# A change to a kernel

A Trainium2 kernel in Tile. Each change is traced through the code before it is run; then its result is given, and at the end why.

## The inputs

From the reference program:

~~~python
D_MODEL = 1024
BATCH = 1
SEQ = 1024
DEPTH = 1
N_HEADS = 8
HEAD_DIM = 64
ATTN_WIDTH = N_HEADS * HEAD_DIM
IDX_HEADS = 8
IDX_DIM = 64
TOPK_MAX = 256
Q_BLOCK = 128
CONV_CH = 512
CONV_WIDTH = 31
D_FF = -(-8 * D_MODEL // (3 * 256)) * 256
N_MOD = 6
EPS = 1e-6
kernel_name = "hybrid_dsa_conformer_gated_block"
_drawn_inputs = setup_inputs
def setup_inputs(seed: int = 0) -> dict:
    key = jax.random.key(seed)
    ks = jax.random.split(key, 20)
    n_in = sum(_in_split_sizes())
    def nrm(k, shape, fan_in, gain=1.0):
        return jax.random.normal(k, shape, jnp.float32) * (gain * fan_in ** -0.5)
    def gain_vec(k, shape):
        return 1.0 + 0.02 * jax.random.normal(k, shape, jnp.float32)
    def small(k, shape):
        return 0.02 * jax.random.normal(k, shape, jnp.float32)
    return {
        "x": jax.random.normal(ks[0], (BATCH, SEQ, D_MODEL), jnp.float32),
        "c": jax.random.normal(ks[1], (BATCH, D_MODEL), jnp.float32),
        "norm_mix_g": gain_vec(ks[2], (DEPTH, D_MODEL)),
        "w_in": nrm(ks[3], (DEPTH, D_MODEL, n_in), D_MODEL),
        "w_dw": nrm(ks[4], (DEPTH, CONV_WIDTH, 1, CONV_CH), CONV_WIDTH),
        "b_dw": small(ks[5], (DEPTH, CONV_CH)),
        "conv_ln_g": gain_vec(ks[6], (DEPTH, CONV_CH)),
        "conv_ln_b": small(ks[7], (DEPTH, CONV_CH)),
        "w_attn_proj": nrm(ks[8], (DEPTH, ATTN_WIDTH, D_MODEL), ATTN_WIDTH),
        "w_conv_proj": nrm(ks[9], (DEPTH, CONV_CH, D_MODEL), CONV_CH),
        "w_out": nrm(ks[10], (DEPTH, D_MODEL, D_MODEL), D_MODEL),
        "norm_ffn_g": gain_vec(ks[11], (DEPTH, D_MODEL)),
        "w_ffn_in": nrm(ks[12], (DEPTH, D_MODEL, 2 * D_FF), D_MODEL),
        "w_ffn_out": nrm(ks[13], (DEPTH, D_FF, D_MODEL), D_FF),
        "w_ada": nrm(ks[14], (DEPTH, D_MODEL, N_MOD * D_MODEL), D_MODEL, 0.5),
        "b_ada": small(ks[15], (DEPTH, N_MOD * D_MODEL)),
        "norm_final_g": gain_vec(ks[16], (D_MODEL,)),
    }
def setup_inputs(seed=0):
    import zlib
    import numpy as np
    out = dict(_drawn_inputs(seed))
    spreads = {}
    factors = {'norm_mix_g': 5.052,
     'b_dw': 8.0,
     'conv_ln_g': 24.801,
     'conv_ln_b': 25.67,
     'norm_ffn_g': 8.0,
     'norm_final_g': 8.029}
    for name, (base, spread) in spreads.items():
        noise = np.random.default_rng([zlib.crc32(name.encode()), seed]).standard_normal(out[name].shape)
        drawn = base * np.exp(spread * noise) if base else spread * noise
        out[name] = __import__('jax').numpy.asarray(drawn.astype(out[name].dtype))
    for name, factor in factors.items():
        out[name] = (out[name] * factor).astype(out[name].dtype)
    return out
~~~

## The kernel

This version passes the check below. Parts that the changes do not touch are left out, as marked.

~~~python
import itertools
import numpy as np
from collections import deque
from contextlib import ExitStack
import concourse.bass as bass
import concourse.tile as tile
from concourse import mybir
from concourse.masks import make_identity
from concourse._compat import with_exitstack
# ... lines 10 to 15 stand in the diff
DRAM = bass.MemoryType.DRAM
P = 128
S = 1024
D = 1024
KC = 8
NH = 8
TB = 8
DFF = 2816
NF = DFF // P
CW = 31
EPS = 1e-6
BIG = 1.0e30
TOPK = 256
RSQRT_MAGIC = float(0x5F3759DF)
C_Q, C_K, C_V, C_QI, C_KI = 0, 512, 1024, 1536, 2048
C_UA, C_UG, C_GA, C_GB = 2120, 2632, 3144, 4168
@with_exitstack
def block_kernel(ctx, tc, x, c, norm_mix_g, w_in, w_dw, b_dw, conv_ln_g, conv_ln_b, w_attn_proj,
                 w_conv_proj, w_out, norm_ffn_g, w_ffn_in, w_ffn_out, w_ada, b_ada, norm_final_g, out):
    nc = tc.nc
    v_ = nc.vector
    s_ = nc.scalar
    g_ = nc.gpsimd
    x = x[0]
    out = out[0]
    w_in = w_in[0]
    w_ffn_in = w_ffn_in[0]
    w_ffn_out = w_ffn_out[0]
    w_ada = w_ada[0]
    w_ap = w_attn_proj[0]
    w_cp = w_conv_proj[0]
    w_o = w_out[0]
    uid = [0]
    def nm(base):
        uid[0] += 1
        return f"{base}_{uid[0]}"
    cpool = ctx.enter_context(tc.tile_pool(name="cpool", bufs=1))
    wpool = ctx.enter_context(tc.tile_pool(name="wpool", bufs=2))
    hpool = ctx.enter_context(tc.tile_pool(name="hpool", bufs=2))
    ps1 = ctx.enter_context(tc.tile_pool(name="ps1", bufs=2, space=PSUM))
    dpool = ctx.enter_context(tc.tile_pool(name="dpool", bufs=1, space=DRAM))
    def pool(stack, name, side="left"):
        return stack.enter_context(tc.tile_pool(name=name, bufs=1, side=side, reuse_waits="tile"))
    def cst(shape, name, dt=F32):
        return cpool.tile(shape, dt, name=name, tag=name)
    def H(name):
        return hpool.tile([P, KC, 2, 512], F32R, name=nm(name), tag="H")
    def pj():
        return ps1.tile([P, 512], F32, name=nm("pj"), tag="pj", bufs=2)
    def pt():
        return ps1.tile([P, 512], F32, name=nm("pt"), tag="pt", bufs=2)
    def pv():
        return ps1.tile([P, 512], F32, name=nm("pv"), tag="pv", bufs=1)
    def qk():
        return ps1.tile([P, 512], F32, name=nm("qk"), tag="qk", bufs=3)
    def dram(name, shape):
        return dpool.tile(list(shape), F32, name=name, tag=name)
    ident = cst([P, P], "ident")
    make_identity(nc, ident)
    ones = cst([P, 1], "ones")
    g_.memset(ones, 1.0)
    def rsqrt(dst, src, n, scale):
        v = cpool.tile([P, n], F32, name=nm("rv"), tag=f"rv{n}", bufs=2)
        hv = cpool.tile([P, n], F32, name=nm("rh"), tag=f"rh{n}", bufs=2)
        tmp = cpool.tile([P, n], F32, name=nm("rs"), tag=f"rs{n}", bufs=2)
        v_.tensor_scalar(v, src, scale, EPS, op0=ALU.mult, op1=ALU.add)
        v_.tensor_scalar(dst.bitcast(I32), v.bitcast(I32), 1, None, op0=ALU.logical_shift_right)
        v_.tensor_scalar(hv, src, -0.5 * scale, -0.5 * EPS, op0=ALU.mult, op1=ALU.add)
        v_.tensor_scalar(dst.bitcast(I32), dst.bitcast(I32), -1.0, RSQRT_MAGIC, op0=ALU.mult, op1=ALU.add)
        for _ in range(3):
            if n == 1:
                v_.scalar_tensor_tensor(tmp, dst, hv, dst, op0=ALU.mult, op1=ALU.mult)
            else:
                v_.tensor_tensor(tmp, hv, dst, op=ALU.mult)
                v_.tensor_tensor(tmp, tmp, dst, op=ALU.mult)
            v_.scalar_tensor_tensor(dst, tmp, 1.5, dst, op0=ALU.add, op1=ALU.mult)
    def after(ins, prev):
        tc.add_manual_dep(ins.ins, prev.ins.name,
                          mybir.DependencyInfo(mybir.DependencyClass.NoSync, mybir.DependencyReason.DATA),
                          reason="order")
    lo_eng = [g_]
    def split_w(st, view, places=None, eng=None):
        hi, lo = places or [wpool.tile([P, 1024], F32R, name=nm(t), tag=t, bufs=2) for t in ("wh", "wl")]
# ... lines 99 to 101 left out
    def load_wcols(w, n0, m=P, nk=KC, places=None, st=None, eng=None):
        if st is None:
            st = wpool.tile([P, 1024], F32, name=nm("ws"), tag="ws", bufs=2)
# ... lines 105 to 124 left out
    cols = cst([P, nrow], "cols")
    dwc = cst([P, CW * 4], "dwc")
# ... lines 127 to 133 left out
    v_.tensor_scalar(ln_half, ln_half, 0.5, None, op0=ALU.mult)
# ... lines 135 to 137 left out
    cact = cst([P, KC], "cact")
    c_col = cols[:, off["c"] : off["c"] + KC]
    s_.activation(cact, c_col, AF.Tanh, scale=0.5)
    v_.scalar_tensor_tensor(cact, cact, 1.0, c_col, op0=ALU.add, op1=ALU.mult)
    v_.tensor_scalar(cact, cact, 0.5, None, op0=ALU.mult)
    mods = cst([P, 48], "mods")
    def norm_tiles(xt, junk):
        n = len(xt)
        ss = cpool.tile([P, n], F32, name=nm("ss"), tag=f"ss{n}", bufs=2)
        rst = cpool.tile([P, n], F32, name=nm("rst"), tag=f"rst{n}", bufs=2)
        for i, t in enumerate(xt):
            s_.activation(junk(i), t, AF.Square, accum_out=ss[:, i : i + 1])
        rsqrt(rst, ss, n, 1.0 / D)
        return rst
    def c_wide(pl):
        t = pl.tile([P, KC, 32], F32, name=nm("c32"), tag="c32", bufs=1)
        g_.memset(t, 0.0)
# ... lines 155 to 158 left out
    sG = cst([P, KC], "sG")
    first_w = []
    with tc.tile_pool(name="start", bufs=1) as st_pool:
        xs, pieces = [], []
        def T(name, tag, bufs, shape=(P, 1024)):
            return st_pool.tile(list(shape), F32, name=nm(name), tag=tag, bufs=bufs)
# ... lines 165 to 200 left out
        def prep_mod(q4):
# ... lines 202 to 215 left out
            ks = slice(2 * q4, 2 * q4 + 2)
# ... lines 217 to 238 left out
            prep_mod(q4)
            prep_h(q4, 0)
            prep_h(q4, 1)
            if q4:
                mm_first(2 * q4 - 2)
                mm_first(2 * q4 - 1)
        mm_first(6)
        mm_first(7)
    def hview(tiles, half, k):
        d = tiles[half][:, k] if not isinstance(tiles[half], list) else tiles[half][k]
        if isinstance(d, tuple):
            return d
        return d[:, 0, :], d[:, 1, :]
    def mm_block(w, rhs, evac, m=P, nk=KC, halves=(0, 1), bank=pj):
        wh, wl = w
        for half in halves:
            p_ = bank()
            for k in range(nk):
                hh, hl = hview(rhs, half, k)
                nc.tensor.matmul(p_[:m], wh[:, k, :], hh, start=(k == 0), stop=False)
                nc.tensor.matmul(p_[:m], wh[:, k, :], hl, start=False, stop=False)
                nc.tensor.matmul(p_[:m], wl[:, k, :], hh, start=False, stop=(k == nk - 1))
            evac(half, p_)
    def mm_steps(load, rhs, evac, m=P, nk=KC, side=0):
        wh, wl = load()
        for half in range(2):
            p_ = pj()
            for k in range(nk):
                hh, hl = hview(rhs, half, k)
                nc.tensor.matmul(p_[:m], wh[:, k, :], hh, start=(k == 0), stop=False)
                nc.tensor.matmul(p_[:m], wh[:, k, :], hl, start=False, stop=False)
                nc.tensor.matmul(p_[:m], wl[:, k, :], hh, start=False, stop=(k == nk - 1))
                if k == nk - 1:
                    evac(half, p_)
                yield
        run_side(side)
    def proj(n0, evac, m=P, side=0, places=None):
        return mm_steps(lambda: load_wcols(w_in, n0, m, places=places), h0, evac, m, side=side)
    fillq = deque()
    owed = [0.0]
    soon = []
    def step():
        if next(fillq[0], fillq) is fillq:
            fillq.popleft()
            return False
        for e in list(soon):
            e[0] -= 1
            if e[0] == 0:
                soon.remove(e)
                e[1]()
        return True
    def fill(n):
        owed[0] += n
        while owed[0] >= 1.0 and fillq:
            if step():
                owed[0] -= 1.0
        if not fillq:
            owed[0] = 0.0
    def drain(gen=None):
        while fillq and (gen is None or gen in fillq):
            step()
        while soon:
            soon.pop(0)[1]()
    def cyc(fs):
        i = 0
        while True:
            yield fs[i % len(fs)]()
            i += 1
    def hs(half):
        return slice(half * 512, half * 512 + 512)
    tstack, astack = ExitStack(), ExitStack()
    tpool = pool(tstack, "tpool")
    c32 = c_wide(tpool)
    apool = pool(astack, "apool", "right")
    def QT(name, shape=(P, 1024), dt=F32R):
        return tpool.tile(list(shape), dt, name=nm(name), tag="qt", bufs=12)
    def HT(name, tag, bufs):
        return tpool.tile([P, 512], F32, name=nm(name), tag=tag, bufs=bufs)
    PCOLS = {2: 768, 3: 512, 4: 640, 5: 768, 6: 896, 7: 1024}
    def PB(name, tb):
# ... lines 319 to 325 stand in the diff
        return dwc[:, j * 4 + cc : j * 4 + cc + 1]
    rows_d = {seg: dram(f"modrow{seg}", (KC, P)) for seg in (2, 5)}
    def rest_mod():
        for a in (2, 4):
            pm = pv()
            def load(k):
                ts = [AT("mst", t, (P, 1024), bufs=2 if t == "PT" else 1) for t in (("PT", "o"), ("PT", "cz"))[k % 2]]
                for i, t in enumerate(ts):
                    nc.sync.dma_start(t, w_ada[k * P : (k + 1) * P, (a + i) * D : (a + i + 1) * D])
                return ts
            ahead = [load(0), load(1)]
            yield
            yield
            for k in range(KC):
                ts = ahead.pop(0)
                for j in range(4):
                    nc.tensor.matmul(pm[32 * j : 32 * j + 32, :], c32[:, k, :], ts[j // 2][:, hs(j % 2)],
                                     start=(k == 0), stop=(k == KC - 1))
                if k + 2 < KC:
                    ahead.append(load(k + 2))
                yield
            r_ = HT("mr", "sg", 3)
            s_.activation(r_, pm, AF.Copy)
            yield
            pc = pt()
            for n in range(4):
                nc.tensor.transpose(pc[:, n * P : (n + 1) * P], r_[:, n * P : (n + 1) * P], ident)
            ms = slice(a * 8, a * 8 + 16)
            four = lambda t, o: t[:, o : o + 16].rearrange("p (j n) -> p j n", j=4)
            v_.tensor_tensor(four(mods, a * 8), pc.rearrange("p (n j z) -> p j n z", n=4, j=4)[:, :, :, 0],
                             four(cols, off["b_ada"] + a * 8), op=ALU.add)
            yield
        mrows.extend(rows_d)
    def mod_rows():
        for seg in mrows:
            pm = pt()
            nc.tensor.transpose(pm[:KC, :P], mods[:, seg * 8 : seg * 8 + 8], ident)
            r_ = HT("mrow", "sg", 3)[:KC, :P]
            s_.activation(r_, pm[:KC, :P], AF.Copy, scale=0.5 if seg == 2 else 1.0)
            nc.scalar.dma_start(rows_d[seg], r_)
    mrows = []
    def conv_pool(cc, z, y, lo, hi, prs, prev):
        after(g_.tensor_scalar(y[:, lo:hi], z[:, lo:hi], tap(cc, CW - 1), col("b_dw", cc), op0=ALU.mult, op1=ALU.add),
              prev)
        yield
        for sft in range(1, CW):
            a = max(lo, sft)
            pr = prs(sft)
            g_.tensor_scalar(pr[:, : hi - a], z[:, a - sft : hi - sft], tap(cc, CW - 1 - sft), 0.0,
                             op0=ALU.mult, op1=ALU.add)
            g_.tensor_tensor(y[:, a:hi], y[:, a:hi], pr[:, : hi - a], op=ALU.add)
            yield
        nc.sync.dma_start(y_d[cc][:, lo:hi], y[:, lo:hi])
        yield
    rest = rest_mod()
    def side_work():
        yield from rest
    sides = [side_work()]
    def run_side(n):
        for _ in range(n):
            next(sides[0], None)
    y_d = [dram(f"y{i}", (P, S)) for i in range(4)]
    z_d = [dram(f"z{i}", (P, S)) for i in range(4)]
    zs = []
    for cc in range(4):
        sg = [HT("usig", "sg", 3) for _ in range(2)]
        z = QT("z", dt=F32)
        def evac_g(half, p_):
            s_.activation(sg[half], p_, AF.Tanh, scale=0.5)
        def evac_a(half, p_):
            v_.scalar_tensor_tensor(z[:, hs(half)], sg[half], 1.0, p_, op0=ALU.add, op1=ALU.mult)
        if cc == 0:
            w_next = load_wcols(w_in, C_UG + P, places=[QT("wq") for _ in range(2)])
            for ev, pp in zip((evac_g, evac_a), first_p):
                for half in range(2):
                    ev(half, pp[half])
        else:
            for n0, ev in ((C_UG, evac_g), (C_UA, evac_a)):
                if cc == 1 and n0 == C_UG:
                    fillq.append(mm_steps(lambda: w_next, h0, ev, side=SU))
                else:
                    places = [QT("wq") for _ in range(2)] if cc == 1 else None
# ... lines 408 to 412 left out
    def conv_tiles(cc):
        z, y = AT("cz", "cz", (P, 1024)), AT("cy", "cy", (P, 1024))
        nc.sync.dma_start(z, z_d[cc])
        return z, y
    def dconv(cc, z, y, end=S, prev=None):
        first = v_.tensor_scalar(y[:, :end], z[:, :end], tap(cc, CW - 1), col("b_dw", cc), op0=ALU.mult, op1=ALU.add)
        if prev is not None:
            after(first, prev)
# ... lines 421 to 427 left out
    KHH = QT("KHH")
    KLL = QT("KLL")
    wiT = QT("wiT", (8, 1024), F32)
# ... lines 431 to 439 left out
    wi = cst([P, TB, 8], "wi")
    fillq.append(proj(C_KI, evac_ki, m=72, side=1))
    drain()
    def stack_q(half, p_, r, q, scale):
        sl = hs(half)
        o = 64 - r
        s_.activation(q[r : r + 64, sl], p_[r : r + 64, :], AF.Copy, scale=scale)
        v_.scalar_tensor_tensor(q[o : o + 64, sl], p_[r : r + 64, :], scale, q[r : r + 64, sl].bitcast(F32),
                                op0=ALU.mult, op1=ALU.subtract)
    def parts(L):
        return [(0, L)] if L <= 512 else [(0, L // 2), (L // 2, L)]
# ... lines 451 to 457 left out
    def proj_qi(jb):
        QSI[jb] = qs = [QT("QSI") for _ in range(2)]
# ... lines 460 to 464 left out
    sgb_d = [dram(f"sgb{i}", (P, S)) for i in range(KC)]
    o_d = [dram(f"o{i}", (P, S)) for i in range(4)]
    q_d = [dram(f"q{i}", (P, S)) for i in range(KC)]
    def gate(n0, dst, side=0):
        def evac(half, p_):
            sg = HT("gsig", "sg", 3)
            s_.activation(sg, p_, AF.Tanh, scale=0.5)
            nc.scalar.dma_start(dst[:, hs(half)], sg)
        return proj(n0, evac, side=side)
    QS, KH, KL, VT = {}, {}, {}, {}
    def proj_q(p):
        QS[p] = qs = [QT("QS") for _ in range(2)]
        def evac_q(half, p_):
            for a in range(2):
                stack_q(half, p_, a * 64, qs[a], 2.0 ** (2 * p + a - 2))
        yield from proj(C_Q + p * P, evac_q)
    def proj_k(p):
        KH[p], KL[p] = kh, kl = [[QT(n) for _ in range(2)] for n in ("KH", "KL")]
        def evac_k(half, p_):
            sl = hs(half)
            for a in range(2):
                r = a * 64
                hh, ll = kh[a], kl[a]
                s_.activation(hh[r : r + 64, sl], p_[r : r + 64, :], AF.Copy)
                v_.tensor_tensor(ll[r : r + 64, sl], p_[r : r + 64, :], hh[r : r + 64, sl].bitcast(F32),
                                 op=ALU.subtract)
                for t_ in (hh, ll):
                    nc.sync.dma_start(t_[64 - r : 128 - r, sl].bitcast(F32), t_[r : r + 64, sl].bitcast(F32))
        yield from proj(C_K + p * P, evac_k)
    def proj_v(p):
        VT[p] = vt = [QT("V", (P, 4, 2, 2, 64)) for _ in range(2)]
        v32s = []
        def evac_v(half, p_):
            v32 = HT("v32", "sg", 3)
            s_.activation(v32, p_, AF.Copy)
            v32s.append(v32)
        def turn(half):
            v32 = v32s[half]
            t_ = pt()
            for i in range(4):
                nc.tensor.transpose(t_[:, i * P : (i + 1) * P], v32[:, i * P : (i + 1) * P], ident)
            tv = t_.rearrange("p (c h d) -> p c h d", c=4, h=2)
            s_.activation(vt[half][:, :, :, 0, :], tv, AF.Copy)
            v_.tensor_tensor(vt[half][:, :, :, 1, :], tv, vt[half][:, :, :, 0, :].bitcast(F32), op=ALU.subtract)
        for i, _ in enumerate(proj(C_V + p * P, evac_v)):
            yield
            if i == KC + 3:
                turn(0)
        soon.append([6, lambda: turn(1)])
    def gb(n, side=0):
        return gate(C_GB + n * P, sgb_d[n], side)
    qis = [proj_qi(jb) for jb in range(4)]
    fillq += qis + [proj_q(0), proj_k(0), proj_v(0)]
    fillq += [gate(C_GA + n * P, sga_d[n], SB) for n in range(KC)] + [gb(n, SB) for n in range(4)]
    fill(8)
    p_ = pt()
    for tb in range(TB):
        nc.tensor.transpose(p_[:, tb * 8 : tb * 8 + 8], wiT[0:8, tb * P : (tb + 1) * P], ident[0:8, 0:8])
    v_.tensor_scalar(wi, p_[:, :64].rearrange("p (a b) -> p a b", b=8), 8.0 ** -0.5, None, op0=ALU.mult)
    for jb in range(4):
        drain(qis[jb])
        for tb in range(2, TB):
            L = (tb + 1) * P
            if tb % 2:
                run_side(SI)
            for a in range(2):
                j = jb * 2 + a
                r = PB("relu", tb)
                for t_, c0, c1 in qk_mm(QSI[jb][a], KHH, KLL, tb):
                    s_.activation(r[:, c0:c1], t_[:, : c1 - c0], AF.Relu, scale=64.0 ** -0.5)
                if j == 0:
                    v_.tensor_scalar(M[tb], r[:, :L], wi[:, tb, 0:1], None, op0=ALU.mult)
                else:
                    v_.scalar_tensor_tensor(M[tb], r[:, :L], wi[:, tb, j : j + 1], M[tb], op0=ALU.mult, op1=ALU.add)
                fill(RI)
    for tb in range(2, TB):
        dsl = M[tb][:, tb * P : (tb + 1) * P]
        last_m = g_.affine_select(dsl, dsl, pattern=[[-1, P]], compare_op=ALU.is_ge, fill=-BIG, base=0,
                                  channel_multiplier=1)
    for _ in rest:
# ... lines 545 to 555 stand in the diff
    for _ in sides[0]:
        pass
    mod_rows()
    gz, gy = (AT(t, "PT", (P, 1024), bufs=2) for t in ("gz", "gy"))
    nc.sync.dma_start(gz, z_d[3])
    for lo in (0, 512):
        for _ in conv_pool(3, gz, gy, lo, lo + 512, lambda i: AT("pr", ("osh", "yl")[i % 2], (P, 512)), last_m):
            pass
# ... lines 564 to 594 stand in the diff
        else:
# ... lines 596 to 632 stand in the diff
    def ln_load(half, i):
        yls[half, i] = yl = AT("yl", "yl", (P, 4, P)) if i % 2 else HT("yl", "sg", 3).rearrange("p (a b) -> p a b", a=4)
        tb = half * 4 + i
        for cc in range(4):
            nc.sync.dma_start(yl[:, cc, :], y_d[cc][:, tb * P : (tb + 1) * P])
    def ln_stats(half, i):
        if i == 0:
            zn[half] = [AT("zn", t, (P, 1024)) for t in ("cy", "cz")]
        yl = yls[half, i]
        t_ = pt()
        for cc in range(4):
            nc.tensor.transpose(t_[:, cc * P : (cc + 1) * P], yl[:, cc, :], ident)
        zv = zn[half][i // 2][:, (i % 2) * 512 : (i % 2) * 512 + 512]
        s_.activation(zv, t_, AF.Copy)
        st6 = cpool.tile([P, 6], F32, name=nm("st6"), tag="st6", bufs=2)
        mv = cpool.tile([P, 2], F32, name=nm("mv"), tag="mv", bufs=2)
        rs = cpool.tile([P, 1], F32, name=nm("rsd"), tag="rsd", bufs=2)
        v_.bn_stats(st6, zv)
        v_.bn_aggr(mv, st6)
        rsqrt(rs, mv[:, 1:2], 1, 1.0)
        v_.tensor_scalar(zv, zv, mv[:, 0:1], rs, op0=ALU.subtract, op1=ALU.mult)
    def ln_back(half, cc):
        t_ = pt()
        for i in range(4):
            o0 = (i % 2) * 512 + cc * P
            nc.tensor.transpose(t_[:, i * P : (i + 1) * P], zn[half][i // 2][:, o0 : o0 + P], ident)
        c32, th = HT("c32", "sg", 3), AT("th", "yl", (P, 512))
        s_.activation(c32, t_, AF.Identity, scale=col("ln_g", cc), bias=col("ln_b", cc))
        s_.activation(th, t_, AF.Tanh, scale=col("ln_g", cc), bias=col("ln_b", cc))
        v_.scalar_tensor_tensor(c32, th, 1.0, c32, op0=ALU.add, op1=ALU.mult)
        nc.scalar.dma_start(c_d[cc][:, hs(half)], c32)
    packs = ([[0], [1, 3], [2]], [[0], [1], [2], [3], [4], [5, 7], [6]])
    pairs = [{} for _ in range(4)]
    groups = [dict(p=p, a=a, half=half) for p in range(4) for a in range(2) for half in range(2)]
# ... lines 667 to 672 stand in the diff
            g_.memset(pair["sums"], 0.0)
        if "pr" not in g:
            if g["half"] == 0:
                t0, t1 = PB("P", 2), PB("P", 3)
                g["pr"] = {0: t0[:, 0:128], 1: t0[:, 128:384], 2: t0[:, 384:768], 3: t1}
            else:
                g["pr"] = {t: PB("P", t) for t in range(4, 8)}
        init = 3.0e38
        res = qk_mm(QS[p][a], KH[p][a], KL[p][a], tb)
        for i, (t_, c0, c1) in enumerate(res):
            m = pair["mins"][:, tb, a, i : i + 1]
            ttr = v_.tensor_tensor_reduce(t_[:, : c1 - c0], t_[:, : c1 - c0], M[tb][:, c0:c1],
                                          -(2.0 ** -(2 * p + a + 1)), init, op0=ALU.add, op1=ALU.min, accum_out=m)
            first_ttr.append(ttr)
            init = m
        for i, (t_, c0, c1) in enumerate(res):
            s_.activation(g["pr"][tb][:, c0:c1], t_[:, : c1 - c0], AF.Exp, scale=-1.0, bias=m,
                          accum_out=pair["sums"][:, tb, a, i : i + 1])
    def turn_pack(g, pk):
        t_ = pt()
        q0 = 0
        where = {}
        for cch in pk:
            where[cch] = q0
            for tb in range(g["half"] * 4, g["half"] * 4 + 4):
                if tb >= cch:
                    nc.tensor.transpose(t_[:, q0 : q0 + P], g["pr"][tb][:, cch * P : (cch + 1) * P], ident)
                    q0 += P
        PT = AT("PT", "PT", (P, 2, 512), F32R, 2)
        s_.activation(PT[:, 0, :q0], t_[:, :q0], AF.Copy)
        v_.tensor_tensor(PT[:, 1, :q0], t_[:, :q0], PT[:, 0, :q0].bitcast(F32), op=ALU.subtract)
        return PT, where
    def pv_pack(g, pk, PT, where):
        p, a, half, pair = g["p"], g["a"], g["half"], pairs[g["p"]]
        last = pk is packs[half][-1]
        if pk is packs[half][0]:
            g["acc"] = pv()
        acc = g["acc"]
        for cch in pk:
            n = min(4, half * 4 + 4 - cch) * P
            lhs = VT[p][cch // 4][:, cch % 4, a, :, :]
            for e in range(2):
                nc.tensor.matmul(acc[:, 512 - n :], lhs, PT[:, e, where[cch] : where[cch] + n],
                                 start=(cch == 0 and e == 0), stop=(last and cch == pk[-1] and e == 1))
        if last:
            r = a * 64
            if "o" not in pair:
                pair["o"] = AT("o", "o", (P, 1024))
            o = pair["o"]
            t2 = AT("osh", "osh", (P, 512))
            os = o[r : r + 64, hs(half)]
            s_.activation(t2[r : r + 64, :], acc[64 - r : 128 - r, :], AF.Copy)
            s_.activation(os, acc[r : r + 64, :], AF.Copy)
            v_.tensor_tensor(os, os, t2[r : r + 64, :], op=ALU.add)
    def pair_sums(p):
        inv = cpool.tile([P, TB, 2], F32, name=nm("inv"), tag="inv", bufs=2)
        sums = pairs[p]["sums"]
        v_.tensor_tensor(inv, sums[:, :, :, 0], sums[:, :, :, 1], op=ALU.add)
        v_.reciprocal(inv, inv)
        pairs[p]["invr"] = []
        for half in range(2):
            invr = HT("invr", "sg", 3) if half else AT("invr", "osh", (P, 512))
            v_.tensor_copy(invr.rearrange("p (t h d) -> p t h d", t=4, h=2),
                           inv[:, half * 4 : half * 4 + 4, :].unsqueeze(3).to_broadcast([P, 4, 2, 64]))
            pairs[p]["invr"].append(invr)
    def pair_end(p, half):
        o, invr = pairs[p]["o"], pairs[p]["invr"][half]
        t_ = pt()
        for i in range(4):
            nc.tensor.transpose(t_[:, i * P : (i + 1) * P], invr[:, i * P : (i + 1) * P], ident)
        v_.tensor_tensor(o[:, hs(half)], o[:, hs(half)], t_, op=ALU.mult)
        if p < 3 and half:
            nc.scalar.dma_start(o_d[p], o)
    mT = [None, None]
    cT = [[], []]
    def split_c(half, cc):
        if half and mT[1] is None:
            mT[1] = H("mT")
        cl = AT("cl", ("cy", "cz")[cc % 2], (P, 512))
        nc.sync.dma_start(cl, c_d[cc][:, hs(half)])
        if half:
            hi, lo = (mT[1][:, 2 * cc + e, 0, :] for e in range(2))
        else:
            d = QT("cT", (P, 2, 512))
            hi, lo = d[:, 0, :], d[:, 1, :]
        s_.activation(hi, cl, AF.Copy)
        v_.tensor_tensor(lo, cl, hi.bitcast(F32), op=ALU.subtract)
# ... lines 760 to 763 left out
    def conv_steps(n):
        if n == 0:
            mT[0] = H("mT")
        sgb = AT("sgb", ("cy", "cz")[n % 2], (P, 1024))
# ... lines 768 to 784 left out
        for at, f, half, gap in LN_AT:
            ln_at.setdefault((2, at + gap * i), []).append((f, half, i))
        ln_at[3, 1 + i] = [(split_2, 0, i)]
    def split_o(p, half, place):
# ... lines 789 to 793 left out
        if isinstance(place, str):
            d = AT("oT", place, (P, 2, 512), F32R, bufs=2 if place == "PT" else 1)
            hi, lo = d[:, 0, :], d[:, 1, :]
        else:
            hi, lo = (AT("oT", t, (P, 512), F32R) for t in place)
# ... lines 799 to 804 left out
    held = deque()
    later = deque()
    point, rate = 0, 0.0
    def tick(p, weight=1):
        nonlocal point
        point += 1
        fill(rate * weight)
# ... lines 812 to 815 left out
    for tb in range(4):
        unit(groups[0], tb)
        fill(2)
    for gi, g in enumerate(groups):
        p, half = g["p"], g["half"]
        if g["a"] == 0 and half == 0:
# ... lines 822 to 825 left out
            if p == 0:
                z2, y2 = conv_tiles(2)
                sides[0] = itertools.chain(*(conv_pool(2, z2, y2, lo, lo + 512, lambda i: AT("pr", "yl", (P, 512)), last_m)
# ... lines 829 to 832 left out
        nxt = deque()
        if gi + 1 < len(groups):
# ... lines 835 to 837 left out
            nxt += [(g1, g1["half"] * 4 + i) for i in range(4)]
        npk = len(packs[half])
        for i, pk in enumerate(packs[half]):
            turned = turn_pack(g, pk)
            tick(p)
            while nxt and nxt[0][1] % 4 < unit_at[half][i]:
                unit(*nxt.popleft())
# ... lines 845 to 856 left out
    while held:
        fill(4)
        pv_pack(*held.popleft())
    while later:
        fill(4)
# ... lines 862 to 866 left out
    sF = cst([P, KC], "sF")
# ... lines 868 to 871 left out
    def load_wrows(w, k, hi, lo, grow):
        st = wpool.tile([P, 1024], F32, name=nm("ws"), tag="ws", bufs=2)
        nc.sync.dma_start(st, w[k * P : (k + 1) * P, :])
        after(v_.tensor_tensor(st, st, grow, op=ALU.mult), last_o[0])
        s_.activation(hi, st, AF.Copy)
        g_.tensor_tensor(lo, st, hi.bitcast(F32), op=ALU.subtract)
    def load_row(dst, seg):
        nc.sync.dma_start(dst, rows_d[seg].rearrange("a b -> (a b)").unsqueeze(0).to_broadcast([P, D]))
    def quarter(name):
        return gpool.tile([P, 4, 2, 512], F32R, name=nm(name), tag="qr", bufs=3)
    def E8(name, dt=F32R):
        return gpool.tile([P, 2, 1024], dt, name=nm(name), tag="e8", bufs=1)
    grow_m = AT("gm", "o", (P, 1024))
# ... lines 885 to 887 left out
    def load_ap(n):
        return load_wcols(w_ap, n * P, P, 4, st=None if n % 2 else AT("wsp", "P2", (P, 512)))
    w_next = load_ap(0)
    for n in range(KC):
        t_ = AT("sga", ("cy", "cz")[n % 2], (P, 1024))
        nc.sync.dma_start(t_, sga_d[n])
        sga = [t_[:, hs(half)] for half in range(2)]
        q = [AT("q", t, (P, 512)) for t in ("osh", "yl")]
# ... lines 896 to 907 left out
        if n == 7:
            wo[n] = [wpool.tile([P, 1024], F32R, name=nm(t), tag=t, bufs=2) for t in ("wh", "wl")]
# ... lines 910 to 920 left out
    def F4(name, shape=(P, 2, 512), dt=F32):
        return fpool.tile(list(shape), dt, name=nm(name), tag="f4", bufs=7)
    def mm_rows(dst, stat, w, first, last):
        sh, sl = stat
        for i, (a, b) in enumerate(((sh, w[0]), (sh, w[1]), (sl, w[0]))):
            for nh in range(2):
                nc.tensor.matmul(dst[nh], a, b[:, hs(nh)], start=(first and i == 0), stop=(last and i == 2))
    d_wo = cyc([qk, qk, qk, pj, pj])
    x2_d = [dram(f"x2{i}", (P, D)) for i in range(TB)]
# ... lines 930 to 940 left out
    def wo_turn(tb, xn):
        half, i = tb // 4, tb % 4
        h32 = F4("h32", (P, KC, P))
        for kk in range(2):
# ... lines 945 to 952 left out
            if half == 0:
                ks, ts_ = slice(kk * 4, kk * 4 + 4), slice(i * P, (i + 1) * P)
# ... lines 955 to 962 left out
    for tb in range(TB):
# ... lines 964 to 986 left out
    def stage_w(c0):
        st = wpool.tile([P, 1024], F32, name=nm("ws"), tag="ws", bufs=2)
        nc.sync.dma_start(st.rearrange("p (k m) -> p k m", m=P), w_ffn_in[:, c0 : c0 + P].rearrange("(k p) m -> p k m", p=P))
        return st[:, 0:512], st[:, 512:1024]
    def W2(name, tag):
        return wpool.tile([P, 2, 512], F32, name=nm(name), tag=tag, bufs=2)
# ... lines 993 to 995 left out
    def prod(bank, a, b, first=True):
        for k in range(4):
            ks = slice(k * P, (k + 1) * P)
            bh, bl = b[:, k, 0, :], b[:, k, 1, :]
            nc.tensor.matmul(bank, a[:, 0, ks], bh, start=(first and k == 0), stop=False, skip_group_check=True)
# ... lines 1001 to 1018 left out
        v_.tensor_tensor(e0, b, e1, op=ALU.add)
# ... lines 1020 to 1040 left out
        v_.tensor_tensor(g0, b, e1, op=ALU.add)
        b = next(d_ffn)
        prod(b, r["S3"], T3)
        v_.tensor_tensor(g1, b, g0, op=ALU.add)
        v_.tensor_tensor(e1, b, e1, op=ALU.add)
        b = next(d_ffn)
        prod(b, r["S4"], B22)
        v_.tensor_tensor(g0, b, g0, op=ALU.add)
        s_.activation(g0, g0, AF.Silu)
        v_.tensor_tensor(g1, g1, g0, op=ALU.mult)
        b = next(d_ffn)
        prod(b, r["A22"], T4)
        v_.tensor_tensor(e1, b, e1, op=ALU.add)
        v_.tensor_tensor(e0, e0, e1, op=ALU.mult)
# ... lines 1055 to 1062 left out
        v_.tensor_tensor(g0, w, g0, op=ALU.add)
        prod(u, r["S3"], T3, False)
        s_.activation(g1, u, AF.Copy)
        v_.tensor_tensor(g1, w, g1, op=ALU.add)
# ... lines 1067 to 1070 left out
        v_.tensor_tensor(g0, b, g0, op=ALU.add)
        s_.activation(g0, g0, AF.Silu)
        v_.tensor_tensor(g1, g1, g0, op=ALU.mult)
        prod(u, r["A22"], T4, False)
        v_.tensor_tensor(e0, u, e0, op=ALU.mult)
# ... lines 1076 to 1081 left out
        v_.tensor_tensor(s1, a21, a22, op=ALU.add)
        v_.tensor_tensor(s2, s1, a11, op=ALU.subtract)
        v_.tensor_tensor(s3, a11, a21, op=ALU.subtract)
        v_.tensor_tensor(s4, a12, s2, op=ALU.subtract)
# ... lines 1086 to 1094 left out
        v_.tensor_tensor(b11, b12, b11, op=ALU.subtract)
        v_.tensor_tensor(b12, b22, b12, op=ALU.subtract)
        v_.tensor_tensor(b22, b22, b11, op=ALU.subtract)
        v_.tensor_tensor(b21, b21, b22, op=ALU.subtract)
        for op, t in (("T1", b11), ("T3", b12), ("T2", b22), ("T4", b21)):
            nc.scalar.dma_start(tb_d[op][j], t)
    for n in range(NPRE):
        r = st_[n] = {}
        r["a"] = stage_w(order[n] * P)
        for i, nme in enumerate(("A11", "A12")):
            r[nme] = split_a(r["a"][i], g_)
# ... lines 1106 to 1110 left out
    def split_t(dst, src, ts_, eng):
        s_.activation(dst[:, :, 0, ts_], src, AF.Copy)
        t = eng.tensor_tensor(dst[:, :, 1, ts_], src, dst[:, :, 0, ts_].bitcast(F32), op=ALU.subtract)
        if eng is v_:
# ... lines 1115 to 1117 left out
    for i in range(4):
        ts_ = slice(i * P, (i + 1) * P)
        u, v = h2b[i][:, 0:4, :], h2b[i][:, 4:8, :]
        b11, b21 = ([h2a[:, o : o + 4, e, ts_].bitcast(F32) for e in range(2)] for o in (0, 4))
        split_t(B22, v, ts_, g_)
        split_t(T1, u, ts_, v_)
        t_op(v_.tensor_tensor(v, v, u, op=ALU.subtract))
        split_t(T2, v, ts_, v_)
        t_op(v_.tensor_tensor(u, v, b11[0], op=ALU.subtract))
        t_op(v_.tensor_tensor(u, u, b11[1], op=ALU.subtract))
        split_t(T3, u, ts_, g_)
        for e in range(2):
            t_op(v_.scalar_tensor_tensor(v, v, -1.0 if e == 0 else 1.0, b21[e], op0=ALU.mult, op1=ALU.add))
        split_t(T4, v, ts_, g_)
    def split_in(n, *names):
# ... lines 1133 to 1135 left out
        for nme in names:
# ... lines 1137 to 1140 left out
            r[nme] = split_a(src, g_ if n < NPRE and nme in ("S3", "S4", "A22") else v_)
    for n in range(NF):
        if n < NPRE:
            st_[n].pop("a")
# ... lines 1145 to 1183 left out
    def mm3(bank, hi, lo, i, first, last):
        ts_ = slice(i * P, (i + 1) * P)
        nc.tensor.matmul(bank, hi[:, 0, ts_], hi[:, 1, :], start=first, stop=False)
# ... lines 1187 to 1201 left out
    ssq = cst([P, TB, 2], "ssq")
    def sq(y, tb, nh, eng=None):
        jk = F4("jk", (P, 512))
        after(s_.activation(jk, y, AF.Square, accum_out=ssq[:, tb, nh : nh + 1]), last_hi[0])
        (eng or g_).tensor_tensor(y, y, gfin[:, hs(nh)], op=ALU.mult)
    def finish(tb0, n, ys, last=False, first=None):
        ss = cpool.tile([P, n], F32, name=nm("ssf"), tag=f"ss{n}", bufs=2)
        rs = cpool.tile([P, n], F32, name=nm("rsf"), tag=f"rst{n}", bufs=2)
        ins = v_.tensor_tensor(ss, ssq[:, tb0 : tb0 + n, 0], ssq[:, tb0 : tb0 + n, 1], op=ALU.add)
        if first:
            after(ins, first[0])
        rsqrt(rs, ss, n, 1.0 / D)
        for i in range(n):
            tb = tb0 + i
            for nh in range(2):
# ... lines 1217 to 1219 left out
                else:
                    s_.activation(y, y, AF.Copy, scale=rs[:, i : i + 1])
# ... lines 1222 to 1224 left out
    def gated(y, tb, nh):
        g_.tensor_tensor(y, y, gate_f[:, hs(nh)], op=ALU.mult)
        xr = F4("xr", (P, 512))
        nc.sync.dma_start(xr, x2_d[tb][:, hs(nh)])
        g_.tensor_tensor(y, y, xr, op=ALU.add)
# ... lines 1230 to 1241 left out
        v_.tensor_tensor(y, p[i], y, op=ALU.add)
# ... lines 1243 to 1280 left out
        v_.tensor_tensor(y, p[i], y, op=ALU.add)
# ... lines 1282 to 1285 left out
    def last_mm(bs):
        for j, (hi, lo) in enumerate(parts_):
# ... lines 1288 to 1298 left out
    finish(0, 4, [(s1b[:, i, :], e5[:, i, :]) for i in range(4)], first=last_y)
    last_mm((2,))
    last_evac(2)
    for i in range(2):
        finish(4 + i, 1, [(y21[i], y22[i])], first=last_y)
# ... lines 1304 to 1324 left out
~~~

## The check

Each version is built for the chip and then run in the instruction-level simulator with its race detector on. The run must end, and the outputs must be finite and agree with the reference within bounds. A version can fail by a data race, a semaphore race, a deadlock, NaN or inf, wrong values, a read of memory that it has not written, or a refusal by the build. The simulator fills memory that was never written with NaN and refuses most reads of bytes that still belong to an earlier tile. Tile gives a tile its slot at its first write; tiles of one tag take their slots in the order in which the code first writes them, while other ready work may be reordered; a deadlock over slots is found when the kernel is built.

## Change 1, to the kernel above

~~~diff
--- before.py
+++ after.py
@@ -10,6 +10,7 @@
 F32 = mybir.dt.float32
 F32R = mybir.dt.float32r
 I32 = mybir.dt.int32
+BF16 = mybir.dt.bfloat16
 AF = mybir.ActivationFunctionType
 ALU = mybir.AluOpType
 PSUM = bass.MemoryType.PSUM
@@ -319,7 +320,10 @@
         return apool.tile([P, PCOLS[tb]], F32, name=nm(name), tag=f"P{tb}", bufs=1)
     def AT(name, tag, shape, dt=F32, bufs=1):
         return apool.tile(list(shape), dt, name=nm(name), tag=tag, bufs=bufs)
-    M = [apool.tile([P, (tb + 1) * P], F32, name=f"M{tb}", tag=f"M{tb}") for tb in range(TB)]
+    MW = [apool.tile([P, max(tb + 1, tb // 6 * 8) * P], F32, name=f"M{tb}", tag=f"M{tb}") if tb else None
+          for tb in range(TB)]
+    M = [MW[tb][:, : (tb + 1) * P] if tb else MW[1][:, P : 2 * P] for tb in range(TB)]
+    g_.memset(MW[6][:, 7 * P :], -BIG)
     NEARLY, NPOOL, SU, SI, SB, RI = 2, 1, 2, 1, 3, 1.4
     RA, S3, SP = 42.0, 58, 2
     def tap(cc, j):
@@ -545,11 +549,8 @@
         pass
     DD = apool.tile([P, 1024], F32, name="DD", tag="cz", bufs=1)
     g_.iota(DD, pattern=[[1, 1024]], base=-896, channel_multiplier=-1, allow_small_or_imprecise_dtypes=True)
-    for tb in range(2):
-        L = (tb + 1) * P
-        v_.tensor_copy(M[tb], DD[:, (7 - tb) * P : 1024])
-        dsl = M[tb][:, tb * P : L]
-        g_.affine_select(dsl, dsl, pattern=[[-1, P]], compare_op=ALU.is_ge, fill=-BIG, base=0, channel_multiplier=1)
+    v_.tensor_copy(M[1], DD[:, 6 * P : 1024])
+    g_.affine_select(M[0], M[0], pattern=[[-1, P]], compare_op=ALU.is_ge, fill=-BIG, base=0, channel_multiplier=1)
     for cc in range(NEARLY):
         dconv(cc, zs[cc], AT("cy", "cy", (P, 1024)))
     drain()
@@ -564,31 +565,28 @@
     blks = [2, 3, 4, 5, 6, 7]
     nb = len(blks)
     nd = 4
+    WIDE = 1024
+    BOUND = float(WIDE - 2 * TOPK + 1)
     F = [cst([P, nb], f"F{i}") for i in range(2)]
     cnt = cst([P, nb], "cnt")
     mk = cst([P, nb], "mk", I32)
     v_.memset(F[0], 0.0)
-    def count(i, op, thr):
+    def count(i, op, thr, first=0.0, jk=None):
         tb = blks[i]
-        jk = PB("jk", tb)
-        v_.tensor_scalar(jk[:, : (tb + 1) * P], M[tb], thr[:, i : i + 1], 0.0, op0=op, op1=ALU.add,
+        jk = PB("jk", tb) if jk is None else jk
+        v_.tensor_scalar(jk[:, : (tb + 1) * P], M[tb], thr[:, i : i + 1], first, op0=op, op1=ALU.add,
                          accum_out=cnt[:, i : i + 1])
     cur = 0
     for it in range(32):
         bit = 31 - it
         mult = -1.0 if bit == 31 else float(2 ** bit)
         for i in range(nd, nb):
+            jk = apool.tile([P, WIDE], BF16, name=nm("jka"), tag=f"P{blks[i]}", bufs=1)
+            s_.activation(jk, MW[blks[i]], AF.Sign, scale=-1.0, bias=F[cur][:, i : i + 1], accum_out=cnt[:, i : i + 1])
+        for i in range(nd):
             L = (blks[i] + 1) * P
-            jk = PB("jka", blks[i])
-            s_.activation(jk[:, :L], M[blks[i]], AF.Sign, scale=-1.0, bias=F[cur][:, i : i + 1],
-                          accum_out=cnt[:, i : i + 1])
-        for i in range(nd):
-            count(i, ALU.is_ge, F[cur])
-        v_.tensor_scalar(mk[:, :nd], cnt[:, :nd], float(TOPK), mult, op0=ALU.is_lt, op1=ALU.mult)
-        for i in range(nd, nb):
-            L = (blks[i] + 1) * P
-            v_.tensor_scalar(mk[:, i : i + 1], cnt[:, i : i + 1], float(L - 2 * TOPK + 1), mult,
-                             op0=ALU.is_gt, op1=ALU.mult)
+            count(i, ALU.is_lt, F[cur], BOUND + 0.5 + TOPK - 1 - L)
+        v_.tensor_scalar(mk, cnt, BOUND, mult, op0=ALU.is_gt, op1=ALU.mult)
         f, n = F[cur].bitcast(I32), F[1 - cur].bitcast(I32)
         if bit > 0:
             v_.scalar_tensor_tensor(n, mk, 1 << (bit - 1), f, op0=ALU.bitwise_xor, op1=ALU.bitwise_xor)
@@ -596,37 +594,39 @@
             v_.tensor_tensor(n, mk, f, op=ALU.bitwise_xor)
         cur = 1 - cur
     V = F[cur]
-    nxt = cst([P, nb], "nxt")
+    least = cst([P, nb], "nxt")
     sel = cst([P, nb], "sel")
-    for i in range(nd, nb):
+    rem = cst([P, nb], "rem")
+    eq, cum = QT("eq", dt=F32), QT("cum", dt=F32)
+    def settle():
+        for i in range(nd, nb):
+            tb = blks[i]
+            L = (tb + 1) * P
+            count(i, ALU.is_gt, V, jk=cum)
+            up, up2 = eq, cum
+            v_.tensor_scalar(up[:, :L], M[tb], V[:, i : i + 1], 2.0 * BIG, op0=ALU.is_le, op1=ALU.mult)
+            v_.tensor_tensor_reduce(up2[:, :L], up[:, :L], M[tb], 1.0, 3.0e38, op0=ALU.add, op1=ALU.min,
+                                    accum_out=least[:, i : i + 1])
+        tl = slice(nd, nb)
+        v_.tensor_scalar(sel[:, tl], cnt[:, tl], float(TOPK), None, op0=ALU.is_ge)
+        v_.tensor_tensor(least[:, tl], least[:, tl], sel[:, tl], op=ALU.mult)
+        v_.tensor_scalar(sel[:, tl], cnt[:, tl], float(TOPK), None, op0=ALU.is_lt)
+        v_.tensor_tensor(V[:, tl], V[:, tl], sel[:, tl], op=ALU.mult)
+        v_.tensor_tensor(V[:, tl], V[:, tl], least[:, tl], op=ALU.add)
+    def block_mask(i):
         tb = blks[i]
-        L = (tb + 1) * P
-        count(i, ALU.is_gt, V)
-        up = PB("up", tb)
-        up2 = AT("up2", "o", (P, 1024))
-        v_.tensor_scalar(up[:, :L], M[tb], V[:, i : i + 1], 2.0 * BIG, op0=ALU.is_le, op1=ALU.mult)
-        v_.tensor_tensor_reduce(up2[:, :L], up[:, :L], M[tb], 1.0, 3.0e38, op0=ALU.add, op1=ALU.min,
-                                accum_out=nxt[:, i : i + 1])
-    tl = slice(nd, nb)
-    v_.tensor_scalar(sel[:, tl], cnt[:, tl], float(TOPK), None, op0=ALU.is_ge)
-    v_.tensor_tensor(nxt[:, tl], nxt[:, tl], sel[:, tl], op=ALU.mult)
-    v_.tensor_scalar(sel[:, tl], cnt[:, tl], float(TOPK), None, op0=ALU.is_lt)
-    v_.tensor_tensor(V[:, tl], V[:, tl], sel[:, tl], op=ALU.mult)
-    v_.tensor_tensor(V[:, tl], V[:, tl], nxt[:, tl], op=ALU.add)
-    for i in range(nb):
-        count(i, ALU.is_gt, V)
-    rem = cst([P, nb], "rem")
-    v_.tensor_scalar(rem, cnt, float(-TOPK), None, op0=ALU.add)
-    for i, tb in enumerate(blks):
+        if i == nd:
+            settle()
+        count(i, ALU.is_gt, V, jk=cum)
+        v_.tensor_scalar(rem[:, i : i + 1], cnt[:, i : i + 1], float(-TOPK), None, op0=ALU.add)
         L = (tb + 1) * P
         dv = DD[:, (7 - tb) * P : 1024]
-        eq = PB("eq", tb)
-        cum = AT("cum", "o", (P, 1024))
         v_.tensor_scalar(eq[:, :L], M[tb], V[:, i : i + 1], -1.0, op0=ALU.is_equal, op1=ALU.mult)
         v_.tensor_tensor_scan(cum[:, :L], eq[:, :L], eq[:, :L], 0.0, op0=ALU.add, op1=ALU.min)
         v_.scalar_tensor_tensor(eq[:, :L], cum[:, :L], rem[:, i : i + 1], eq[:, :L], op0=ALU.is_ge, op1=ALU.mult)
         v_.scalar_tensor_tensor(eq[:, :L], M[tb], V[:, i : i + 1], eq[:, :L], op0=ALU.is_le, op1=ALU.add)
         v_.scalar_tensor_tensor(M[tb], eq[:, :L], -BIG, dv, op0=ALU.mult, op1=ALU.add)
+    masks = {tb: i for i, tb in enumerate(blks)}
     c_d = [dram(f"c{i}", (P, S)) for i in range(4)]
     zn = {}
     yls = {}
@@ -667,6 +667,8 @@
     first_ttr = []
     def unit(g, tb):
         p, a, pair = g["p"], g["a"], pairs[g["p"]]
+        if tb in masks:
+            block_mask(masks.pop(tb))
         if not pair:
             for n in ("sums", "mins"):
                 pair[n] = cpool.tile([P, TB, 2, 2], F32, name=nm(n), tag=n, bufs=2)
~~~

### Trace

1. The diff, hunk by hunk.
   - Adds the `BF16` name.
   - `MW`/`M`: tags M1..M7 in `apool`. M[0] becomes a view of MW[1], MW[6] grows to 1024 columns, and a memset writes its columns 896 to 1023.
   - Setup of M[0] and M[1] shrinks to one copy and one select.
   - Search: `first` and `jk` arguments, bf16 junk in tags P6/P7, full-width Sign, and one compare into `mk` for all six columns.
   - After the search: `eq` and `cum` move from tags P{tb} and "o" to tag "qt". The work is wrapped in `settle` and `block_mask`, and `masks` is new.
   - `unit` calls `block_mask` on the first visit to each tb in 2..7.

2. Shapes of MW. For tb=1, max(2, 0)=2, giving 256 columns. tb=5 gives 768. tb=6 gives max(7, 8)=8, so 1024. tb=7 gives 1024. M0 loses 512 bytes per partition and M6 gains 512, so the sum is unchanged. `eq` and `cum` join a tag already sized 1024 x 4 bytes x 12. The bf16 junk is 2048 bytes in slots of 3584 (P6) and 4096 (P7). Space closes.

3. Does M[0] as a view of MW[1] hold the old values? DD[p, j] = j - 896 - p. The old M[0] was DD[:, 896:1024], so column c held c - p. The new M[1] is DD[:, 768:1024], and its columns 128 to 255 also hold c - p. The select keeps p - c >= 0 and puts -BIG elsewhere, which serves as both the old M[1] diagonal and the old M[0]. No printed line writes M[0] alone afterwards; `unit` only reads it.

4. Who writes all of MW[6] before the Sign reads it? `v_.tensor_scalar(M[tb], r[:, :L], ...)` at j=0 writes columns 0 to 895 and the later heads update them. `affine_select` covers 768 to 895, and `g_.memset(MW[6][:, 7 * P :], -BIG)` covers 896 to 1023. MW[7] has L=1024. All bytes are written and tracked on the same tile.

5. Arithmetic of the ACT count. Sign(F - M) sums to n_lt - n_gt. With n_ge = n and e ties, over 1024 columns this is 1024 - 2n + e. For tb=6 the 128 padding columns each add +1 as long as F > -1e30. The first negative trial is 0 ^ -1 ^ 2^30 = 0xBFFFFFFF, near -2, and the next is about -3.7e19, still above. Each row of tb>=2 has at least 257 live entries, so the search does not go further down with scores of ordinary size. BOUND = 1024 - 512 + 1 = 513. n=255 gives at least 514, so true. n=256, e=1 gives 513, so false. n=256, e=2 gives 514, so true, an overshoot that the old bound L - 511 shared and `settle` deals with.

6. Arithmetic of the DVE count. `first` = 513 + 0.5 + 256 - 1 - L = 768.5 - L. If it is added once, cnt > 513 means n_lt > L - 255.5, so n_lt >= L - 255 and n_ge <= 255, which is the old `is_lt` 256. First trip (tb=2): L=384, first=384.5. n_ge=255 gives n_lt=129 and cnt=513.5, true. n_ge=256 gives 128 and 512.5, false. Last (tb=5): L=768, first=0.5. n_lt=513 gives 513.5, true. All sums are exact in fp32.

7. Is the second scalar the accumulator's start, or an addend per element? The old value 0.0 does not tell them apart. If added per element, tb=2 would accumulate 384 x 384.5 and the search would be wrong. The printed lines fit `op1` as the reduction, with the old code obtaining a count from it, but do not prove it. The sibling `tensor_tensor_reduce` takes its start in that place, chained by `init = m`. The Trainium skill does not say which applies to this form. The reading as a start value is the consistent one, but it remains the main risk.

8. Is the bf16 junk legal? ScalarE computes in fp32 internally, and the Trainium skill page on activation tables says that the accumulator output adds fp32 results. `cnt` is F32 and ±1 is exact in bf16. The output is in SBUF, so the narrow-write rule for PSUM does not apply. `mk` is I32 over all six columns, written from six `cnt` columns that ACT (4, 5) and DVE (0 to 3) filled, across tracked accesses.

9. Lazy masks: is each M[tb] masked before use? groups[0] (p=0, a=0, half=0) runs tb 0..3: blocks 0 and 1 at tb 2 and 3. groups[1] runs tb 4..7. At tb=4 and 5, i=2 and 3. At tb=6, i=4 equals nd, so `settle` runs on raw M[6] and M[7] and corrects V[:, 4:6]. At tb=7, i=5 masks M[7]. Later groups find `masks` empty. The mask precedes `tensor_tensor_reduce` in code, so the RAW is tracked. `rem` is filled by column before its read.

10. Scratch inside `settle`: `count` writes `cum` as junk, then `up`=eq is written, then `cum` takes the reduce. In `block_mask`, `cum` is junk, `eq` is written, and the scan fills `cum`. Every read of [:, :L] follows a write of that width. The rename to `least` keeps the later `nxt = deque()` from rebinding what the closure reads. No printed line rebinds V or `rem`.

11. Slots of "qt", 12 of them. The `drain()` before the search finishes the index projections and pair 0: QS 2, KH 2, KL 2, VT 2 = 8 live. `cum` and `eq` make 10. Could pair 1's eight tiles block them? Those are first written later in code. QS[1] fills 12, and KH[1][0] needs a slot, which `eq` or `cum` can give. Their release needs only `block_mask` for tb 4..7, whose operands are M, V, DD and `cnt`: no PSUM bank, no projection, no side work. After it the tag stands as in the old schedule. No cycle.

12. DD sits in tag "cz" with one slot and is now read up to tb=7, while `conv_tiles(2)` at gi=0 puts z2 in "cz" earlier in code. Does z2 overwrite DD? Its DMA takes the slot only after DD's release, following its last reader. Does DD's release wait on z2? The readers are the DVE copy into M[1] and the DVE mask ops of step 9, with no input from z2, y2 or `conv_pool`. The z2 DMA is held while other ready work passes. The Pool memset of pair 0's sums comes before in code. Lines 829 to 832 are partly left out; the shown part only chains `conv_pool` after `last_m`. This closes as delay only.

13. Tag "o" loses `up2` and `cum`, so `pair["o"]` merely waits less. P2..P7 junk tiles precede the "P" tiles of the units in code order, as before.

14. Weighing. The slot changes (DD held across the z2 allocation, `eq`/`cum` across pair 1) close because the masks depend only on vector data already available. The counts agree under the start-value reading. The riskiest new operand is `first` in `count`, supported by the half-integer bound and the `init` form of its sibling. The forecast is a pass, with wrong values as the alternative should the scalar be applied per element.

Verdict before the run: it passes the check (chance of passing: 77 in 100).

### Result

The version passed the check. It also gave the right result on a Trainium2 chip.

## Why change 1 passed

A near version deadlocked:

~~~text
DeadlockException: Deadlock detected!
Tile sums_952_4970 (needed by I-4972, InstMemset from kernel.py::675) is waiting for a slot of tag 'sums' of pool 'cpool' (bufs=2); all of that tag's slots are held by sums_685_3654, sums_808_4266.
Tile cz_701_3732 (needed by I-3734, InstDMACopy from kernel.py::419) is waiting for a slot of tag 'cz' of pool 'apool' (bufs=1); all of that tag's slots are held by DD_1987.
Tile jk_697_3690 (needed by I-3691, InstTensorScalarPtr from kernel.py::577) is waiting for a slot of tag 'P2' of pool 'apool' (bufs=1); all of that tag's slots are held by P_687_3657.
[cut]
~~~

From that version to this one:

~~~diff
--- before.py
+++ after.py
@@ -572,8 +572,8 @@
     mk = cst([P, nb], "mk", I32)
     v_.memset(F[0], 0.0)
-    def count(i, op, thr, each=0.0):
+    def count(i, op, thr, first=0.0, jk=None):
         tb = blks[i]
-        jk = PB("jk", tb)
-        v_.tensor_scalar(jk[:, : (tb + 1) * P], M[tb], thr[:, i : i + 1], each, op0=op, op1=ALU.add,
+        jk = PB("jk", tb) if jk is None else jk
+        v_.tensor_scalar(jk[:, : (tb + 1) * P], M[tb], thr[:, i : i + 1], first, op0=op, op1=ALU.add,
                          accum_out=cnt[:, i : i + 1])
     cur = 0
@@ -586,5 +586,5 @@
         for i in range(nd):
             L = (blks[i] + 1) * P
-            count(i, ALU.is_lt, F[cur], (BOUND + 0.5 + TOPK - 1 - L) / L)
+            count(i, ALU.is_lt, F[cur], BOUND + 0.5 + TOPK - 1 - L)
         v_.tensor_scalar(mk, cnt, BOUND, mult, op0=ALU.is_gt, op1=ALU.mult)
         f, n = F[cur].bitcast(I32), F[1 - cur].bitcast(I32)
@@ -603,5 +603,5 @@
             tb = blks[i]
             L = (tb + 1) * P
-            count(i, ALU.is_gt, V)
+            count(i, ALU.is_gt, V, jk=cum)
             up, up2 = eq, cum
             v_.tensor_scalar(up[:, :L], M[tb], V[:, i : i + 1], 2.0 * BIG, op0=ALU.is_le, op1=ALU.mult)
@@ -618,5 +618,5 @@
         if i == nd:
             settle()
-        count(i, ALU.is_gt, V)
+        count(i, ALU.is_gt, V, jk=cum)
         v_.tensor_scalar(rem[:, i : i + 1], cnt[:, i : i + 1], float(-TOPK), None, op0=ALU.add)
         L = (tb + 1) * P
~~~

The easiest place to break is the scratch for `count` inside `block_mask`, now called from `unit`. `unit(groups[0], 0)` builds t0 = `PB("P", 2)`, the only slot of tag P2, and the `AF.Exp` of tb 0, 1 and 2 all write into it. At tb=2 `block_mask` runs before that block's scores and Exp. In the near version its count wrote `PB("jk", tb)`, also tag P2. The message shows this: jk_697_3690 waits for P2, held by P_687_3657. That tile cannot be released until tb=2's Exp has written it and it has been read, and the Exp needs M[2], which needs the count. The cz and sums waits are likely downstream: DD_1987 is held until the last mask.

`count(i, ALU.is_gt, V, jk=cum)` takes the junk from "qt", so nothing asks for P2 between t0's first and last write. Only t0 spans earlier units; the tiles for tb 3 to 7 are first written after their own mask. The old kernel ran every count before any unit.

The rule comes from the message and Tile's slot rule: a single slot held by a half-filled tile cannot serve work that the tile's remaining writes need. A build deadlock gives no program, so the near version never reached a chip.

The trace in hindsight. The forecast was right. Steps 9, 11 and 12 carried it: masks before use, the "qt" slots, and DD in "cz" released by vector work alone. Step 10 recorded `cum` as junk but not why that matters. Step 13 is true of the search's junk tiles, yet never asks what tag P2 holds when tb=2 is masked, which is where the near version stopped. The result settles step 7: the scalar is added once. Per element, tb=2 would gain 384 x 384.5 = 147648 and always exceed 513. Steps 11 and 12 rested partly on left-out lines (the queueing of pair 1 and the rest of the `conv_pool` chain).

To carry over. When a block of work is moved from before a loop to inside it, list each scratch tag that it writes and check whether a tile of that tag is already partly filled at that point and still has writes that need the moved work's result.
